# Group RMS statistics of the SSD output: squares summed on GpSimd into a reused SBUF tile, one PE column sum per group, ScalarE square root read directly from PSUM

A Trainium2 kernel in raw Bass, reviewed for correctness before it was run.

## The reference

~~~python
import jax, jax.numpy as jnp
from jax import lax
import numpy as np
D_MODEL = 1024
BATCH = 1
SEQ = 512
DEPTH = 2
N_MIXERS = 2
SSD_EXPAND = 2
D_INNER = SSD_EXPAND * D_MODEL
HEAD_DIM = 64
N_SSD_HEADS = D_INNER // HEAD_DIM
N_SSD_GROUPS = 4
HEADS_PER_GROUP = N_SSD_HEADS // N_SSD_GROUPS
D_STATE = 128
SSD_CONV = 4
CHUNK = 128
D_XBC = D_INNER + 2 * N_SSD_GROUPS * D_STATE
D_IN_PROJ = D_INNER + D_XBC + N_SSD_HEADS
DT_MIN = 1e-3
DT_MAX = 1e-1
A_MIN = 1.0
A_MAX = 16.0
POOL_WINDOWS = (2, 4, 8, 16)
N_POOL_GROUPS = len(POOL_WINDOWS)
POOL_GROUP_DIM = D_MODEL // N_POOL_GROUPS
D_FF = 2816
FFN_CONV = 3
EPS = 1e-6
kernel_name = 'hybrid_ssd_pool_convffn_trunk'
def rms_norm(x, w):
    xf = x.astype(jnp.float32)
    xf = xf * lax.rsqrt(jnp.mean(xf * xf, axis=-1, keepdims=True) + EPS)
    return (xf * w.astype(jnp.float32)).astype(x.dtype)
def causal_depthwise_conv(x, w, b):
    k = w.shape[0]
    y = lax.conv_general_dilated(x, w[:, None, :].astype(x.dtype), window_strides=(1,),
                                 padding=[(k - 1, 0)],
                                 dimension_numbers=('NWC', 'WIO', 'NWC'),
                                 feature_group_count=x.shape[-1])
    return y + b.astype(x.dtype)
def segsum_decay(a_cum):
    q = a_cum.shape[-1]
    mask = jnp.tril(jnp.ones((q, q), dtype=bool))
    diff = a_cum[..., :, None] - a_cum[..., None, :]
    return jnp.exp(jnp.where(mask, diff, -jnp.inf))
def ssd_chunked(xh, dt, a, bm, cm):
    b, l, h, p = xh.shape
    g, n = bm.shape[2], bm.shape[3]
    r = h // g
    nc = l // CHUNK
    xf = xh.astype(jnp.float32).reshape(b, nc, CHUNK, g, r, p)
    dtc = dt.reshape(b, nc, CHUNK, g, r)
    bc = bm.astype(jnp.float32).reshape(b, nc, CHUNK, g, n)
    cc = cm.astype(jnp.float32).reshape(b, nc, CHUNK, g, n)
    a_dt = jnp.moveaxis(dtc * a.reshape(g, r), 2, -1)
    a_cum = jnp.cumsum(a_dt, axis=-1)
    xdt = xf * dtc[..., None]
    decay = segsum_decay(a_cum)
    cb = jnp.einsum('bclgn,bcsgn->bcgls', cc, bc)
    y_diag = jnp.einsum('bcgls,bcgrls,bcsgrp->bclgrp', cb, decay, xdt)
    decay_to_end = jnp.exp(a_cum[..., -1:] - a_cum)
    states = jnp.einsum('bcsgn,bcgrs,bcsgrp->bcgrpn', bc, decay_to_end, xdt)
    chunk_decay = jnp.exp(a_cum[..., -1])
    def step(carry, inp):
        st, dec = inp
        return carry * dec[..., None, None] + st, carry
    h0 = jnp.zeros((b, g, r, p, n), jnp.float32)
    _, prev = lax.scan(step, h0, (jnp.moveaxis(states, 1, 0), jnp.moveaxis(chunk_decay, 1, 0)))
    prev = jnp.moveaxis(prev, 0, 1)
    y_off = jnp.einsum('bclgn,bcgrpn,bcgrl->bclgrp', cc, prev, jnp.exp(a_cum))
    return (y_diag + y_off).reshape(b, l, h, p)
def ssd_mixer(u, w_in, conv_w, conv_b, dt_bias, a_log, d_skip, norm_w, w_out):
    b, l, _ = u.shape
    zxbcdt = u @ w_in.astype(u.dtype)
    z, xbc, dt = jnp.split(zxbcdt, [D_INNER, D_INNER + D_XBC], axis=-1)
    xbc = jax.nn.silu(causal_depthwise_conv(xbc, conv_w, conv_b))
    xs, bm, cm = jnp.split(xbc, [D_INNER, D_INNER + N_SSD_GROUPS * D_STATE], axis=-1)
    xh = xs.reshape(b, l, N_SSD_HEADS, HEAD_DIM)
    bm = bm.reshape(b, l, N_SSD_GROUPS, D_STATE)
    cm = cm.reshape(b, l, N_SSD_GROUPS, D_STATE)
    dt = jax.nn.softplus(dt.astype(jnp.float32) + dt_bias.astype(jnp.float32))
    a = -jnp.exp(a_log.astype(jnp.float32))
    y = ssd_chunked(xh, dt, a, bm, cm)
    y = y + d_skip.astype(jnp.float32)[:, None] * xh.astype(jnp.float32)
    y = y.reshape(b, l, D_INNER) * jax.nn.silu(z.astype(jnp.float32))
    yg = y.reshape(b, l, N_SSD_GROUPS, D_INNER // N_SSD_GROUPS)
    yg = yg * lax.rsqrt(jnp.mean(yg * yg, axis=-1, keepdims=True) + EPS)
    y = (yg.reshape(b, l, D_INNER) * norm_w.astype(jnp.float32)).astype(u.dtype)
    return y @ w_out.astype(u.dtype)
def pool_mixer(u, w_pool, scale):
    b, l, d = u.shape
    uf = u.astype(jnp.float32)
    cs = jnp.pad(jnp.cumsum(uf, axis=1), ((0, 0), (1, 0), (0, 0)))
    pos = jnp.arange(1, l + 1, dtype=jnp.float32)[None, :, None]
    groups = []
    for k, w in enumerate(POOL_WINDOWS):
        cg = cs[..., k * POOL_GROUP_DIM:(k + 1) * POOL_GROUP_DIM]
        lagged = jnp.pad(cg, ((0, 0), (w - 1, 0), (0, 0)))[:, :l]
        mean = (cg[:, 1:] - lagged) / jnp.minimum(pos, float(w))
        groups.append(mean - uf[..., k * POOL_GROUP_DIM:(k + 1) * POOL_GROUP_DIM])
    mixed = jnp.stack(groups, axis=2)
    out = jnp.einsum('blgc,gcd->blgd', mixed, w_pool.astype(jnp.float32)).reshape(b, l, d)
    return (out * scale.astype(jnp.float32)).astype(u.dtype)
def conv_ffn(u, w_up, conv_w, conv_b, w_down):
    h = u @ w_up.astype(u.dtype)
    h = causal_depthwise_conv(h, conv_w, conv_b)
    gate, val = jnp.split(h, 2, axis=-1)
    return (jax.nn.silu(gate) * val) @ w_down.astype(u.dtype)
def setup_inputs(seed: int = 0) -> dict:
    key = jax.random.key(seed)
    ks = jax.random.split(key, 24)
    n_ssd = (DEPTH + N_MIXERS - 1) // N_MIXERS
    n_pool = DEPTH // N_MIXERS
    nrm = jax.random.normal
    x = nrm(ks[0], (BATCH, SEQ, D_MODEL), jnp.float32)
    ssd_w_in = nrm(ks[1], (n_ssd, D_MODEL, D_IN_PROJ), jnp.float32) * D_MODEL ** -0.5
    ssd_conv_w = nrm(ks[2], (n_ssd, SSD_CONV, D_XBC), jnp.float32) * SSD_CONV ** -0.5
    ssd_conv_b = nrm(ks[3], (n_ssd, D_XBC), jnp.float32) * 0.01
    u = jax.random.uniform(ks[4], (n_ssd, N_SSD_HEADS), jnp.float32)
    dt0 = jnp.exp(u * (np.log(DT_MAX) - np.log(DT_MIN)) + np.log(DT_MIN))
    ssd_dt_bias = dt0 + jnp.log(-jnp.expm1(-dt0))
    ssd_a_log = jnp.log(jax.random.uniform(ks[5], (n_ssd, N_SSD_HEADS), jnp.float32, A_MIN, A_MAX))
    ssd_d = 1.0 + 0.1 * nrm(ks[6], (n_ssd, N_SSD_HEADS), jnp.float32)
    ssd_norm_w = 1.0 + 0.1 * nrm(ks[7], (n_ssd, D_INNER), jnp.float32)
    ssd_w_out = nrm(ks[8], (n_ssd, D_INNER, D_MODEL), jnp.float32) * D_INNER ** -0.5
    pool_w = nrm(ks[9], (n_pool, N_POOL_GROUPS, POOL_GROUP_DIM, POOL_GROUP_DIM), jnp.float32) * POOL_GROUP_DIM ** -0.5
    pool_scale = 1.0 + 0.1 * nrm(ks[10], (n_pool, D_MODEL), jnp.float32)
    ffn_w_up = nrm(ks[11], (DEPTH, D_MODEL, 2 * D_FF), jnp.float32) * D_MODEL ** -0.5
    ffn_conv_w = nrm(ks[12], (DEPTH, FFN_CONV, 2 * D_FF), jnp.float32) * FFN_CONV ** -0.5
    ffn_conv_b = nrm(ks[13], (DEPTH, 2 * D_FF), jnp.float32) * 0.01
    ffn_w_down = nrm(ks[14], (DEPTH, D_FF, D_MODEL), jnp.float32) * D_FF ** -0.5
    norm_mix_pre = 1.0 + 0.1 * nrm(ks[15], (DEPTH, D_MODEL), jnp.float32)
    norm_mix_post = 1.0 + 0.1 * nrm(ks[16], (DEPTH, D_MODEL), jnp.float32)
    norm_ffn_pre = 1.0 + 0.1 * nrm(ks[17], (DEPTH, D_MODEL), jnp.float32)
    norm_ffn_post = 1.0 + 0.1 * nrm(ks[18], (DEPTH, D_MODEL), jnp.float32)
    return {'x': x, 'ssd_w_in': ssd_w_in, 'ssd_conv_w': ssd_conv_w, 'ssd_conv_b': ssd_conv_b,
            'ssd_dt_bias': ssd_dt_bias, 'ssd_a_log': ssd_a_log, 'ssd_d': ssd_d,
            'ssd_norm_w': ssd_norm_w, 'ssd_w_out': ssd_w_out, 'pool_w': pool_w,
            'pool_scale': pool_scale, 'ffn_w_up': ffn_w_up, 'ffn_conv_w': ffn_conv_w,
            'ffn_conv_b': ffn_conv_b, 'ffn_w_down': ffn_w_down, 'norm_mix_pre': norm_mix_pre,
            'norm_mix_post': norm_mix_post, 'norm_ffn_pre': norm_ffn_pre,
            'norm_ffn_post': norm_ffn_post}
def reference(x, ssd_w_in, ssd_conv_w, ssd_conv_b, ssd_dt_bias, ssd_a_log, ssd_d,
              ssd_norm_w, ssd_w_out, pool_w, pool_scale, ffn_w_up, ffn_conv_w, ffn_conv_b,
              ffn_w_down, norm_mix_pre, norm_mix_post, norm_ffn_pre, norm_ffn_post):
    for i in range(DEPTH):
        j = i // N_MIXERS
        h = rms_norm(x, norm_mix_pre[i])
        if i % N_MIXERS == 0:
            mix = ssd_mixer(h, ssd_w_in[j], ssd_conv_w[j], ssd_conv_b[j], ssd_dt_bias[j],
                            ssd_a_log[j], ssd_d[j], ssd_norm_w[j], ssd_w_out[j])
        else:
            mix = pool_mixer(h, pool_w[j], pool_scale[j])
        x = x + rms_norm(mix, norm_mix_post[i])
        f = conv_ffn(rms_norm(x, norm_ffn_pre[i]), ffn_w_up[i], ffn_conv_w[i], ffn_conv_b[i],
                     ffn_w_down[i])
        x = x + rms_norm(f, norm_ffn_post[i])
    return x
_drawn_inputs = setup_inputs
def setup_inputs(seed=0):
    import zlib
    import numpy as np
    out = dict(_drawn_inputs(seed))
    spreads = {}
    factors = {'ssd_conv_b': 4.5, 'ffn_conv_b': 5.133}
    for name, (base, spread) in spreads.items():
        noise = np.random.default_rng([zlib.crc32(name.encode()), seed]).standard_normal(out[name].shape)
        drawn = base * np.exp(spread * noise) if base else spread * noise
        out[name] = __import__('jax').numpy.asarray(drawn.astype(out[name].dtype))
    for name, factor in factors.items():
        out[name] = (out[name] * factor).astype(out[name].dtype)
    return out
~~~

## The kernel before

This version passed the check below.

Parts that the change does not touch are left out, as marked.

~~~python
from contextlib import ExitStack
import concourse.bass as bass
from concourse import mybir
F32 = mybir.dt.float32
F32R = mybir.dt.float32r
ALU = mybir.AluOpType
ACT = mybir.ActivationFunctionType
P = 128
EPS = 1e-6
POOL_WINDOWS = (2, 4, 8, 16)
EDGE = 16
def hybrid_trunk(nc, x, ssd_w_in, ssd_conv_w, ssd_conv_b, ssd_dt_bias, ssd_a_log, ssd_d, ssd_norm_w,
                 ssd_w_out, pool_w, pool_scale, ffn_w_up, ffn_conv_w, ffn_conv_b, ffn_w_down,
                 norm_mix_pre, norm_mix_post, norm_ffn_pre, norm_ffn_post, out):
    T, D = x.shape[1:]
    DB = D // P
    NCH = T // P
    HALF = T // 2
    D_INNER = ssd_w_out.shape[1]
    IB = D_INNER // P
    HEADS = ssd_a_log.shape[1]
    G = 4
    HPG = HEADS // G
    HD = D_INNER // HEADS
    D_XBC = ssd_conv_w.shape[2]
    CB = D_XBC // P
    SSD_TAPS = ssd_conv_w.shape[1]
    D_FF = ffn_w_down.shape[1]
    FB = D_FF // P
    FFN_TAPS = ffn_conv_w.shape[1]
    QPG = IB // G
    OFF = [(0, 1), (0, 2), (0, 3), (1, 2), (1, 3), (2, 3)]
    assert (T, DB, NCH, IB, HPG, HD, CB, FB) == (512, 8, 4, 16, 8, 64, 24, 22)
    SLAB = 2 * D
    BC_SLABS = (CB - IB) // 2
    X_SLABS = IB // 2
    Z_SLABS = IB // 2
    OUT_SLABS = IB // 2
    UP_SLABS = FB
    DOWN_SLABS = FB // 2
    S_BC = 0
    S_X = S_BC + BC_SLABS
    S_Z = S_X + 1
    S_OUT = S_X + X_SLABS + Z_SLABS
    S_UP = [S_OUT + OUT_SLABS, 0]
    S_DOWN = [S_UP[0] + UP_SLABS, 0]
    S_POOL = S_DOWN[0] + DOWN_SLABS
# ... lines 48 to 57 left out
    ROWS = {}
# ... lines 59 to 63 left out
    PAR_ROWS = at
    PAR_TILES = (PAR_ROWS + P - 1) // P
# ... lines 66 to 79 left out
    with ExitStack() as ctx:
        def sb(name, shape, dt=F32, scope=ctx):
            return scope.enter_context(nc.sbuf_tensor(name, shape, dt))
        def sem(name):
            return ctx.enter_context(nc.semaphore(name))
        bank = ctx.enter_context(nc.psum_tensor("bank", [P, 8, T], F32))
# ... lines 86 to 93 left out
        upper = sb("upper", [P, P])
        ones = sb("ones", [P, P])
        eps = sb("eps", [P, 1])
        tmp = sb("tmp", [P, 4, T])
        pre_b = sb("pre_b", [P, D])
        post_b = sb("post_b", [P, D])
        ss_f, rms_f, rr_f = (sb(n, [P, 4, NCH]) for n in ("ss_f", "rms_f", "rr_f"))
        ss_x, rms_x, rr_x = (sb(n, [P, 4, NCH]) for n in ("ss_x", "rms_x", "rr_x"))
        group_ms = sb("group_ms", [P, G, NCH])
        win_main = sb("win_main", [P, len(POOL_WINDOWS), P])
        win_first = sb("win_first", [P, len(POOL_WINDOWS), EDGE])
        win_carry = sb("win_carry", [P, len(POOL_WINDOWS), EDGE])
        KB = 256
        with ExitStack() as scope:
            par_rows = sb("par_rows", [P, PAR_TILES, P], scope=scope)
        mixer = ExitStack()
        xbc = sb("xbc", [P, CB, T], scope=mixer)
        with ExitStack() as scope:
            cb_diag = [sb(f"cb_diag{s}", [P, T], scope=scope) for s in range(2)]
            cb_off = [sb(f"cb_off{s}", [P, len(OFF), P], scope=scope) for s in range(2)]
            xdt = sb("xdt", [P, T], scope=scope)
            xde = sb("xde", [P, len(OFF), P], scope=scope)
            decay = sb("decay", [P, 2, 2, T], scope=scope)
            from_start = sb("from_start", [P, 2, T], scope=scope)
            gate = sb("gate", [P, T], scope=scope)
            sq = sb("sq", [P, T], scope=scope)
            group_scale = sb("group_scale", [P, T], scope=scope)
            SM = [P, NCH, HEADS]
            v_dt, e_dt, u_dt, d_dt, l_dt, z_dt = (sb(n, SM, scope=scope) for n in
                                                  ("v_dt", "e_dt", "u_dt", "d_dt", "l_dt", "z_dt"))
            dt, a_dt, a_cum, to_end, chunk_decay = (sb(n, SM, scope=scope) for n in
                                                    ("dt", "a_dt", "a_cum", "to_end", "chunk_decay"))
            end_dt = sb("end_dt", [P, len(OFF), HEADS], scope=scope)
            heads_in = sb("heads_in", [P, 3, HEADS], scope=scope)
            neg_a = sb("neg_a", [P, HEADS], scope=scope)
            d_pair = sb("d_pair", [P, IB], scope=scope)
        mixer.close()
        with ExitStack() as scope:
            sb("gap_y", [P, 32 * KB], scope=scope)
            y_hi = [sb(f"y_hi{s}", [P, 2, T], F32R, scope=scope) for s in range(2)]
            y_lo = [sb(f"y_lo{s}", [P, 2, T], F32R, scope=scope) for s in range(2)]
        with ExitStack() as scope:
            act_hi = sb("act_hi", [P, FB, T], F32R, scope=scope)
            act_lo = sb("act_lo", [P, FB, T], F32R, scope=scope)
        with ExitStack() as scope:
            wf_hi = [sb(f"wf_hi{s}", [P, SLAB], F32R, scope=scope) for s in range(2)]
            wf_lo = [sb(f"wf_lo{s}", [P, SLAB], F32R, scope=scope) for s in range(2)]
# ... lines 141 to 144 left out
            pool_scale_b = sb("pool_scale_b", [P, D], scope=scope)
        with ExitStack() as scope:
            sb("gap_dt", [P, 64 * KB], scope=scope)
            wdt_raw = sb("wdt_raw", [P, DB, HEADS], scope=scope)
            wdt_hi = sb("wdt_hi", [P, DB, HEADS], F32R, scope=scope)
            wdt_lo = sb("wdt_lo", [P, DB, HEADS], F32R, scope=scope)
        ac_dram = nc.dram_tensor("ac_dram", (HEADS, T), F32, kind="Internal").ap()
        slab_in = [sem("slab_in0"), sem("slab_in1")]
        hi_ready, lo_ready = sem("hi_ready"), sem("lo_ready")
        pool_scaled = sem("pool_scaled")
        blk_done, dt_mm, z_done = sem("blk_done"), sem("dt_mm"), sem("z_done")
        rows_used, f_done = sem("rows_used"), sem("f_done")
        consts, consts_step, win_ready = sem("consts"), sem("consts_step"), sem("win_ready")
        params_in, heads_loaded = sem("params_in"), sem("heads_loaded")
        par_T, par_ready = sem("par_T"), sem("par_ready")
        x_in = [sem(f"x_in{c}") for c in range(NCH)]
        pre_in, post_in, second_in = sem("pre_in"), sem("post_in"), sem("second_in")
        f_sq, f_rms, f_rr, t_ready, x_new = sem("f_sq"), sem("f_rms"), sem("f_rr"), sem("t_ready"), sem("x_new")
        x_sq, x_rms, x_rr, xn_ready = sem("x_sq"), sem("x_rms"), sem("x_rr"), sem("xn_ready")
        tr_done, h_hi_ready, h_ready = sem("tr_done"), sem("h_hi_ready"), sem("h_ready")
        out_stored = sem("out_stored")
        wdt_in, wdt_hi_ready, wdt_ready = sem("wdt_in"), sem("wdt_hi_ready"), sem("wdt_ready")
        dt_feat_ready, dt_T = sem("dt_feat_ready"), sem("dt_T")
        dt_vec, dt_act, cum_ready, end_ready = sem("dt_vec"), sem("dt_act"), sem("cum_ready"), sem("end_ready")
        ac_rows_mm, ac_rows_ready, ac_stored = sem("ac_rows_mm"), sem("ac_rows_ready"), sem("ac_stored")
        rows_in, fs_in = [sem("rows_in0"), sem("rows_in1")], [sem("fs_in0"), sem("fs_in1")]
        conv_tap, conv_part, conv_done, conv_silu = sem("conv_tap"), sem("conv_part"), sem("conv_done"), sem("conv_silu")
        cb_mm, diag_ready, off_ready = sem("cb_mm"), sem("diag_ready"), sem("off_ready")
        x_tok_mm, xdt_ready, xde_ready = sem("x_tok_mm"), sem("xdt_ready"), sem("xde_ready")
        diff_ready, relu_ready, exp_ready, m_ready = sem("diff_ready"), sem("relu_ready"), sem("exp_ready"), sem("m_ready")
        fs_ready, yo_mm, yd_mm, gate_ready = sem("fs_ready"), sem("yo_mm"), sem("yd_mm"), sem("gate_ready")
        y_step, y_done = sem("y_step"), sem("y_done")
        ysq_ready, sum_mm, gsum_ready = sem("ysq_ready"), sem("sum_mm"), sem("gsum_ready")
        grms_ready, grr_ready, spread_mm, gs_ready = sem("grms_ready"), sem("grr_ready"), sem("spread_mm"), sem("gs_ready")
        yn_ready, y_hi_ready, y_ready = sem("yn_ready"), sem("y_hi_ready"), sem("y_ready")
        gate_silu, u_ready, act_hi_ready, act_ready = sem("gate_silu"), sem("u_ready"), sem("act_hi_ready"), sem("act_ready")
        PRIMED = {
            "vector": [u_ready, act_ready],
        }
        def prime(eng, name):
            for s in PRIMED[name]:
                eng.sem_inc(s, 1)
        def col(name, i):
            c = ROWS[name] + i
            return par[:, c:c + 1] if isinstance(i, int) else par[:, bass.ds(c, 1)]
        def by_cols(tile):
            return tile[:].rearrange("p (k n) -> p k n", n=2 * P)
        def by_rows(tile):
            return tile[:].rearrange("p (k n) -> p k n", n=D)
        def by_group(tile):
            return tile[:].rearrange("p (g k n) -> p g k n", g=G, k=2)
        def chunked(ap, n=P):
            return ap.rearrange("p (c l) -> p c l", l=n)
        def cs(c):
            return slice(c * P, (c + 1) * P)
        ASIDE = {S_UP[0]: 0, S_UP[0] + 1: 1, S_POOL: 0}
        def w_parts(n, i=0):
            if isinstance(i, int) and n + 2 * i in ASIDE:
                return wf_hi[ASIDE[n + 2 * i]], wf_lo[ASIDE[n + 2 * i]]
            return w_hi[n % 2], w_lo[n % 2]
        def load(sp, n, source, view, i=0):
            if n >= 2:
# ... lines 207 to 229 left out
        def f_stats_act(act, u, c):
            at = 4 * u + c + 1
            act.wait_ge(f_done, at)
            act.activation(stage[:, c, :], f_view(c), ACT.Square, accum_out=ss_f[:, u, c:c + 1]).then_inc(f_sq, 1)
            act.wait_ge(f_sq, at)
            act.activation(rms_f[:, u, c:c + 1], ss_f[:, u, c:c + 1], ACT.Sqrt, bias=eps[:, 0:1],
                           scale=1.0 / D).then_inc(f_rms, 1)
        def renew_dve(dve, u, c, post, post_ready):
            at = 4 * u + c + 1
            dve.wait_ge(f_rms, at)
            dve.reciprocal(rr_f[:, u, c:c + 1], rms_f[:, u, c:c + 1]).then_inc(f_rr, 1)
            if c == 0:
                dve.wait_ge(*post_ready)
            dve.wait_ge(f_rr, at)
            dve.scalar_tensor_tensor(stage[:, c, :], f_view(c), rr_f[:, u, c:c + 1], post[:, :], ALU.mult,
                                     ALU.mult).then_inc(t_ready, 1)
            dve.wait_ge(t_ready, at)
            dve.tensor_tensor(xres[:, c, :], xres[:, c, :], stage[:, c, :], ALU.add).then_inc(x_new, 1)
        def x_stats_act(act, v, c):
            at = 4 * v + c + 1
            if v == 0:
                act.wait_ge(x_in[c], 16)
            else:
                act.wait_ge(x_new, 4 * (v - 1) + c + 1)
            act.activation(stage[:, c, :], xres[:, c, :], ACT.Square, accum_out=ss_x[:, v, c:c + 1]).then_inc(x_sq, 1)
            act.wait_ge(x_sq, at)
            act.activation(rms_x[:, v, c:c + 1], ss_x[:, v, c:c + 1], ACT.Sqrt, bias=eps[:, 0:1],
                           scale=1.0 / D).then_inc(x_rms, 1)
        def scale_dve(dve, v, c, pre, pre_ready):
            at = 4 * v + c + 1
            dve.wait_ge(x_rms, at)
            dve.reciprocal(rr_x[:, v, c:c + 1], rms_x[:, v, c:c + 1]).then_inc(x_rr, 1)
            if c == 0:
                dve.wait_ge(*pre_ready)
            dve.wait_ge(x_rr, at)
            dve.scalar_tensor_tensor(stage[:, c, :], xres[:, c, :], rr_x[:, v, c:c + 1], pre[:, :], ALU.mult,
                                     ALU.mult).then_inc(xn_ready, 1)
# ... lines 267 to 279 left out
        def features_dve(dve, v, c):
            for j in range(2):
                dve.wait_ge(h_hi_ready, 8 * v + 2 * c + j + 1)
                dve.tensor_tensor(h_lo[:, 4 * j:4 * j + 4, cs(c)], chunked(bank[:, 2 * c + j, :]),
                                  h_hi[:, 4 * j:4 * j + 4, cs(c)].bitcast(F32), ALU.subtract).then_inc(h_ready, 1)
        def first_blocks_pe(pe, v, slabs, between):
            for half in range(2):
# ... lines 287 to 302 left out
        def last_tap(act, slot, source, w, b):
            act.activation(tmp[:, slot, :], bank[:, source, :], ACT.Identity, bias=b, scale=w).then_inc(conv_tap, 1)
        def other_taps(dve, count, part, slot, source, weights):
            dve.wait_ge(conv_tap, count + 1)
            n = len(weights)
            for j, w in enumerate(weights):
                back = j + 1
                if j:
                    dve.wait_ge(conv_part, part + j)
                dve.scalar_tensor_tensor(tmp[:, slot, back:], bank[:, source, 0:T - back], w,
                                         tmp[:, slot, back:], ALU.mult, ALU.add
                                         ).then_inc(conv_part if j < n - 1 else conv_done, 1)
        X0 = CB - IB
        BC_BANK = [0, 1, 2, 3, 4, 5, 6, 1]
# ... lines 317 to 328 left out
        def tap_act(act, n):
# ... lines 330 to 332 left out
            if n >= 4:
                act.wait_ge(conv_silu, n - 3 if n < X0 + 2 else n - 1)
            last_tap(act, conv_slot(n), conv_bank(n), col("conv_w", (SSD_TAPS - 1) * CB + xbc_of(n)),
                     col("conv_b", xbc_of(n)))
        def silu_act(act, n):
            act.wait_ge(conv_done, n + 1)
            act.activation(xbc[:, xbc_of(n), :], tmp[:, conv_slot(n), :], ACT.Silu).then_inc(conv_silu, 1)
        def taps_dve(dve, n):
            other_taps(dve, n, 2 * n, conv_slot(n), conv_bank(n),
# ... lines 342 to 344 left out
        DT_STEPS = 16
        def dt_feat_act(act):
            act.wait_ge(dt_mm, 1)
            act.activation(sq[0:HEADS, :], bank[0:HEADS, 7, :], ACT.Copy).then_inc(dt_feat_ready, 1)
        def dt_chain_act(act):
            act.wait_ge(heads_loaded, 48)
            act.activation(neg_a[:, :], heads_in[:, 1, :], ACT.Exp).then_inc(dt_act, 1)
            act.wait_ge(dt_vec, 1)
            act.activation(e_dt[:], v_dt[:], ACT.Abs).then_inc(dt_act, 1)
            act.wait_ge(dt_act, 2)
            act.activation(e_dt[:], e_dt[:], ACT.Exp, scale=-1.0).then_inc(dt_act, 1)
            act.wait_ge(dt_vec, 2)
            act.activation(l_dt[:], u_dt[:], ACT.Ln).then_inc(dt_act, 1)
        def ac_rows_act(act):
            act.wait_ge(ac_rows_mm, 1)
# ... lines 360 to 426 left out
        def dt_sums_pe(pe):
# ... lines 428 to 433 left out
            pe.matmul(bank[:, 2, 0:NCH * HEADS], upper[:], rhs, start=True, stop=True)
            pe.matmul(bank[:, 3, 0:NCH * HEADS], ones[:], rhs, start=True, stop=True).then_inc(cum_ready, 1)
        X_BANK, Z_BANK, TOK_BANK, YO_BANK, YD_BANK = 1, 4, 5, 6, 7
        CB_BANK = [0, 2, 3, 3]
        CB_AT = [0, 0, 0, 2 * P]
        SPREAD_BANK = [0, 0, 0, 3]
# ... lines 440 to 452 left out
        def cb_pe(pe, g):
# ... lines 454 to 463 left out
            for c in range(NCH):
                n = T - c * P
                mm = pe.matmul(bank[:, CB_BANK[c], CB_AT[c]:CB_AT[c] + n], xbc[:, IB + g, cs(c)],
                               xbc[:, IB + G + g, c * P:T], start=True, stop=True)
            mm.then_inc(cb_mm, 1)
        def off_act(act, g):
            act.wait_ge(cb_mm, g + 1)
            if g >= 2:
                act.wait_ge(yo_mm, QPG * (g - 1))
            off = cb_off[g % 2]
            for j, (i, b, n) in enumerate(((0, 0, 3), (3, 2, 2), (5, 3, 1))):
# ... lines 475 to 483 left out
        def x_tok_pe(pe, p):
            pe.wait_ge(conv_silu, X0 + p + 1)
            if p:
                pe.wait_ge(xdt_ready, p)
                pe.wait_ge(xde_ready, 3 * p)
            for c in range(NCH):
                mm = pe.transpose(bank[:, TOK_BANK, cs(c)], xbc[:, p, cs(c)], ident[:])
            mm.then_inc(x_tok_mm, 1)
        def z_pe(pe, p):
            n = S_Z + 2 * (p // 2)
            if p % 2 == 0:
                pe.wait_ge(lo_ready, n + 1)
            if p:
                pe.wait_ge(gate_ready, p)
            block_product(pe, bank[:, Z_BANK, :], n % 2, p % 2).then_inc(z_done, 1)
        def sums_pe(pe, p):
            pe.wait_ge(ysq_ready, p + 1)
            if p < IB - QPG:
                pe.wait_ge(y_step, 3 * p + 1)
            if p == IB - QPG:
                pe.wait_ge(off_ready, 3 * G)
            elif p % QPG == 0 and p:
                pe.wait_ge(gsum_ready, p // QPG)
            for c in range(NCH):
                at = NCH * (p % QPG) + c
                mm = pe.matmul(bank[:, sum_bank(p // QPG), at:at + 1], sq[:, cs(c)], ones[:, 0:1], start=True, stop=True)
            mm.then_inc(sum_mm, 1)
        def sum_bank(g):
            return YO_BANK if g < G - 1 else 2
        def y_pe(pe, p):
            pe.wait_ge(xde_ready, 3 * (p + 1))
            if p % QPG == 0:
                pe.wait_ge(off_ready, 3 * (p // QPG + 1))
            if p:
                pe.wait_ge(y_step, 3 * (p - 1) + 1)
            for c in range(1, NCH):
                froms = [i for i, (a, b) in enumerate(OFF) if b == c]
                for i in froms:
                    mm = pe.matmul(bank[:, YO_BANK, cs(c)], xde[:, i, :], cb_off[p // QPG % 2][:, i, :],
                                   start=i == froms[0], stop=i == froms[-1])
            mm.then_inc(yo_mm, 1)
            pe.wait_ge(xdt_ready, p + 1)
            pe.wait_ge(m_ready, p + 1)
            if p:
                pe.wait_ge(y_step, 3 * (p - 1) + 2)
            for c in range(NCH):
                for h in range(2):
                    mm = pe.matmul(bank[h * HD:(h + 1) * HD, YD_BANK, cs(c)],
                                   xdt[:, c * P + h * HD:c * P + (h + 1) * HD], decay[:, p % 2, h, cs(c)],
                                   start=True, stop=True)
            mm.then_inc(yd_mm, 1)
        def spread_pe(pe, g):
            pe.wait_ge(grr_ready, g + 1)
            if g < G - 1:
                pe.wait_ge(diag_ready, 3 * (g + 2))
                pe.wait_ge(off_ready, 3 * (g + 2))
            for c in range(NCH):
                mm = pe.matmul(bank[:, SPREAD_BANK[g], cs(c)], group_ms[:, g, c:c + 1].to_broadcast([P, P]), ident[:],
                               start=True, stop=True)
            mm.then_inc(spread_mm, 1)
        def scan_pe(pe, k):
            x_tok_pe(pe, k)
            z_pe(pe, k)
            if k:
                sums_pe(pe, k - 1)
            y_pe(pe, k)
            if k % QPG == 1 and k > QPG:
                spread_pe(pe, k // QPG - 1)
            if k + 2 < IB:
                pe.wait_ge(conv_done, X0 + k + 2)
                block_pe(pe, X0 + k + 2, S_X + 2 * ((k + 2) // 2))
            else:
                s = k + 2 - IB
                pe.wait_ge(lo_ready, S_OUT + s + 1)
                pe.wait_ge(y_ready, s + 1)
                if s == 0:
                    pe.wait_ge(conv_done, CB)
                    pe.wait_ge(gs_ready, G - 1)
                out_chunk(pe, s, 0)
            if k % QPG == 2 and k < IB - QPG:
                cb_pe(pe, k // QPG + 1)
        def relu_act(act, p):
            act.wait_ge(diff_ready, p + 1)
            act.activation(decay[:, p % 2, :, :], decay[:, p % 2, :, :], ACT.Relu).then_inc(relu_ready, 1)
        def decay_act(act, p):
            relu_act(act, p)
            act.wait_ge(relu_ready, p + 1)
            act.activation(decay[:, p % 2, :, :], decay[:, p % 2, :, :], ACT.Exp, scale=-1.0).then_inc(exp_ready, 1)
            act.wait_ge(fs_in[p % 2], 32 * (p // 2 + 1))
            act.activation(from_start[:, p % 2, P:], from_start[:, p % 2, P:], ACT.Exp).then_inc(fs_ready, 1)
        def gate_act(act, p):
            act.wait_ge(z_done, p + 1)
            if p:
                act.wait_ge(y_done, p)
            act.activation(gate[:, :], bank[:, Z_BANK, :], ACT.Silu).then_inc(gate_ready, 1)
        def square_act(act, p):
            act.wait_ge(y_done, p + 1)
            if p:
                act.wait_ge(sum_mm, p)
            act.activation(sq[:, :], xbc[:, p, :], ACT.Square).then_inc(ysq_ready, 1)
        def rms_act(act, g):
            act.wait_ge(gsum_ready, g + 1)
            act.activation(group_ms[:, g, :], group_ms[:, g, :], ACT.Sqrt, bias=eps[:, 0:1],
                           scale=1.0 / (D_INNER // G)).then_inc(grms_ready, 1)
        def group_scale_act(act, g):
            act.wait_ge(spread_mm, g + 1)
            act.wait_ge(yn_ready, QPG * g)
            act.activation(group_scale[:, :], bank[:, SPREAD_BANK[g], :], ACT.Copy).then_inc(gs_ready, 1)
        def y_hi_act(act, s):
            act.wait_ge(yn_ready, 2 * s + 2)
            if s >= 2:
                act.wait_ge(rows_used, s - 1)
            else:
                act.wait_ge(cb_mm, G)
            act.activation(y_hi[s % 2][:, :, :], xbc[:, 2 * s:2 * s + 2, :], ACT.Copy).then_inc(y_hi_ready, 1)
        def scan_act(act, k):
            n = S_X + 2 + k
# ... lines 601 to 606 left out
            if k + 1 < IB:
                decay_act(act, k + 1)
            if k % QPG == QPG - 1 and k < IB - 1:
                off_act(act, k // QPG + 1)
            if k % 2 == 1:
                split_hi(act, n, 0, (z_done, k + 1))
            if k + 1 < IB:
                silu_act(act, X0 + k + 1)
            gate_act(act, k)
            if k % QPG == 0 and k:
                rms_act(act, k // QPG - 1)
            if k % QPG == 1 and k > QPG:
                group_scale_act(act, k // QPG - 1)
# ... lines 620 to 637 left out
        def x_dt_dve(dve, p):
# ... lines 639 to 646 left out
            if p:
                dve.wait_ge(yo_mm, p)
            else:
                dve.wait_ge(end_ready, 4)
            for c, i, n in ((0, 0, 3), (1, 3, 2), (2, 5, 1)):
# ... lines 652 to 655 left out
        def y_off_dve(dve, p):
            dve.wait_ge(fs_ready, p + 1)
            dve.wait_ge(yo_mm, p + 1)
            dve.tensor_tensor(tmp[:, 3, P:], bank[:, YO_BANK, P:], from_start[:, p % 2, P:],
                              ALU.mult).then_inc(y_step, 1)
        def y_dve(dve, p):
            dve.wait_ge(yd_mm, p + 1)
            dve.scalar_tensor_tensor(tmp[:, 2, :], xbc[:, p, :], d_pair[:, p:p + 1], bank[:, YD_BANK, :],
                                     ALU.mult, ALU.add).then_inc(y_step, 1)
            dve.wait_ge(y_step, 3 * p + 2)
            dve.tensor_tensor(tmp[:, 2, P:], tmp[:, 2, P:], tmp[:, 3, P:], ALU.add).then_inc(y_step, 1)
            dve.wait_ge(y_step, 3 * p + 3)
            dve.wait_ge(gate_ready, p + 1)
            dve.tensor_tensor(xbc[:, p, :], tmp[:, 2, :], gate[:, :], ALU.mult).then_inc(y_done, 1)
        def gsum_dve(dve, g):
            dve.wait_ge(sum_mm, QPG * (g + 1))
            dve.tensor_reduce(group_ms[:, g, :], bank[:, sum_bank(g), 0:QPG * NCH].rearrange("p (q c) -> p c q", c=NCH),
                              mybir.AxisListType.X, ALU.add).then_inc(gsum_ready, 1)
        def grr_dve(dve, g):
            dve.wait_ge(grms_ready, g + 1)
            dve.reciprocal(group_ms[:, g, :], group_ms[:, g, :]).then_inc(grr_ready, 1)
        def norm_dve(dve, p):
            dve.wait_ge(gs_ready, p // QPG + 1)
            dve.wait_ge(ysq_ready, p + 1)
            dve.scalar_tensor_tensor(xbc[:, p, :], xbc[:, p, :], col("ssd_norm", p), group_scale[:, :], ALU.mult,
                                     ALU.mult).then_inc(yn_ready, 1)
        def y_lo_dve(dve, s):
            dve.wait_ge(y_hi_ready, s + 1)
            dve.tensor_tensor(y_lo[s % 2][:, :, :], xbc[:, 2 * s:2 * s + 2, :], y_hi[s % 2][:, :, :].bitcast(F32),
                              ALU.subtract).then_inc(y_ready, 1)
        def scan_dve(dve, k):
            n, q, g = S_X + 2 + k, k % QPG, k // QPG
            if k + 1 < IB:
                diff_dve(dve, k + 1)
            x_dt_dve(dve, k)
            if q == QPG - 1 and k < IB - 1:
                diag_dve(dve, g + 1)
            if k % 2 == 0:
                split_lo(dve, n)
            if k + 1 < IB:
                taps_dve(dve, X0 + k + 1)
            if q == 1 and g:
                grr_dve(dve, g - 1)
            if k + 1 < IB:
                mask_dve(dve, k + 1)
            y_off_dve(dve, k)
            if q == 0 and g:
                gsum_dve(dve, g - 1)
            if k % 2 == 1:
                split_lo(dve, n)
            y_dve(dve, k)
            for p in range(IB):
                if k == [QPG * (p // QPG) + 6, QPG * (p // QPG) + 7, QPG * (p // QPG) + 8, QPG * (p // QPG) + 8][p % QPG]:
                    norm_dve(dve, p)
            if k == IB - 3:
                y_lo_dve(dve, 0)
            if k == IB - 2:
                y_lo_dve(dve, 1)
        def rows_chunk(pe, n, xs, c, first=False, last=False, between=None):
            wh, wl = (by_rows(t) for t in w_parts(n))
            for k, (xh, xl) in enumerate(xs):
                for x, w, start, stop in ((xh, wh, first and k == 0, False), (xh, wl, False, False),
                                          (xl, wh, False, last and k == 1)):
                    for j in range(2):
                        mm = pe.matmul(bank[:, 2 * c + j, :], x[:, cs(c)], w[:, k, j * T:(j + 1) * T],
                                       start=start, stop=stop)
                if between is not None and k == 0:
                    between()
            return mm
        def first_rows(pe, n, xs, banks_read):
            for c in range(NCH):
                if c == 2:
                    pe.wait_ge(*banks_read)
                mm = rows_chunk(pe, n, xs, c, first=True)
            mm.then_inc(rows_used, 1)
        def next_rows(pe, n, xs):
# ... lines 732 to 734 left out
        def last_rows(pe, n, xs, ready, chunk0=None, chunk1=None):
# ... lines 736 to 739 left out
            for c in range(2):
                rows_chunk(pe, n + 1, xs[1], c, last=True).then_inc(f_done, 1)
            rows_chunk(pe, n, xs[0], 2)
            rows_chunk(pe, n + 1, xs[1], 2, last=True).then_inc(f_done, 1)
            if chunk0 is not None:
                chunk0()
            rows_chunk(pe, n, xs[0], 3)
            rows_chunk(pe, n + 1, xs[1], 3, last=True, between=chunk1).then_inc(f_done, 1)
        def out_xs(s):
            return [(y_hi[s % 2][:, k, :], y_lo[s % 2][:, k, :]) for k in range(2)]
        def out_chunk(pe, s, c):
            return rows_chunk(pe, S_OUT + s, out_xs(s), c, first=s == 0)
        def out_open_pe(pe):
            pe.wait_ge(y_step, 3 * IB - 1)
            out_chunk(pe, 0, 3)
            sums_pe(pe, IB - 1)
            pe.wait_ge(gate_ready, IB)
            out_chunk(pe, 0, 2)
            spread_pe(pe, G - 1)
            out_chunk(pe, 1, 3)
            pe.wait_ge(gs_ready, G)
            out_chunk(pe, 0, 1).then_inc(rows_used, 1)
            out_chunk(pe, 1, 2)
            out_chunk(pe, 1, 1).then_inc(rows_used, 1)
        def out_pe(pe):
            for s in range(2, OUT_SLABS - 1):
                pe.wait_ge(lo_ready, S_OUT + s + 1)
                pe.wait_ge(y_ready, s + 1)
                if s < OUT_SLABS - 2:
                    next_rows(pe, S_OUT + s, out_xs(s))
                else:
                    last_rows(pe, S_OUT + s, [out_xs(s), out_xs(s + 1)], (y_ready, OUT_SLABS),
                              lambda: transposes_pe(pe, 1, 0), lambda: transposes_pe(pe, 1, 1))
        def down_xs(s):
            return [(act_hi[:, 2 * s + k, :], act_lo[:, 2 * s + k, :]) for k in range(2)]
        def down_pe(pe, l, chunk0=None, chunk1=None):
            for s in range(DOWN_SLABS - 1):
# ... lines 777 to 779 left out
                if s == 0:
                    first_rows(pe, n, down_xs(0), (conv_done, CONV0[l] + 2 * FB))
                elif s < DOWN_SLABS - 2:
                    next_rows(pe, n, down_xs(s))
                else:
                    last_rows(pe, n, [down_xs(s), down_xs(s + 1)], (act_ready, 1 + FB * l + FB), chunk0, chunk1)
        CONV0 = [CB, CB + 2 * FB]
# ... lines 787 to 957 left out
        @block.gpsimd
        def _(pool):
            n = [0]
            def step(ins):
                n[0] += 1
                ins.then_inc(consts_step, 1)
                pool.wait_ge(consts_step, n[0])
            pool.memset(par_rows[:, PAR_TILES - 1, :], 0.0).then_inc(consts, 1)
            pool.memset(eps[:], EPS).then_inc(consts, 1)
            step(pool.memset(ident[:], 0.0))
            pool.affine_select(out=ident[:], in_=ident[:], compare_op=ALU.not_equal, fill=1.0, base=0,
                               pattern=[[-1, P]], channel_multiplier=1).then_inc(consts, 1)
            step(pool.memset(ones[:], 1.0))
            pool.affine_select(out=upper[:], in_=ones[:], compare_op=ALU.is_ge, fill=0.0, base=0,
                               pattern=[[1, P]], channel_multiplier=-1).then_inc(consts, 1)
            pool.wait_ge(consts, 4)
            for g, w in enumerate(POOL_WINDOWS):
                step(pool.memset(win_main[:, g, :], 1.0 / w))
                step(pool.memset(win_first[:, g, :], 1.0 / w))
                step(pool.memset(win_carry[:, g, :], 1.0 / w))
                for t in range(w - 1):
                    step(pool.memset(win_first[:, g, t:t + 1], 1.0 / (t + 1)))
                for tile, n_t in ((win_main, P), (win_first, EDGE)):
                    step(pool.affine_select(out=tile[:, g, :], in_=tile[:, g, :], compare_op=ALU.is_ge, fill=0.0,
                                            base=0, pattern=[[1, n_t]], channel_multiplier=-1))
                    step(pool.affine_select(out=tile[:, g, :], in_=tile[:, g, :], compare_op=ALU.is_ge, fill=0.0,
                                            base=w - 1, pattern=[[-1, n_t]], channel_multiplier=1))
                    step(pool.tensor_tensor(tile[:, g, :], tile[:, g, :], ident[:, 0:n_t], ALU.subtract))
                step(pool.affine_select(out=win_carry[:, g, :], in_=win_carry[:, g, :], compare_op=ALU.is_ge,
                                        fill=0.0, base=-(P + 1 - w), pattern=[[-1, EDGE]], channel_multiplier=1))
            pool.sem_inc(win_ready, 1)
        @block.tensor
        def _(pe):
            pe.wait_ge(consts, 4)
            transposes_pe(pe, 0, 0)
            transposes_pe(pe, 0, 1)
            pe.wait_ge(params_in, 16 * len(par_pieces))
            for t in range(PAR_TILES):
                mm = pe.transpose(bank[:, 7, cs(t)], par_rows[:, t, :], ident[:])
            mm.then_inc(par_T, 1)
            first_blocks_pe(pe, 0, S_BC, {(0, 1): 2, (1, 1): 3})
            dt_product_pe(pe)
            for n in range(4, X0):
                block_pe(pe, n, S_BC + n // 2)
# ... lines 1002 to 1017 left out
            up_pe(pe, 0, 1)
            with pe.Fori(2, UP_SLABS // 2) as i:
                up_pe(pe, 0, i)
            down_pe(pe, 0, lambda: pool_mix_pe(pe, 0))
# ... lines 1022 to 1145 left out
        def _(dve):
# ... lines 1147 to 1173 left out
            end_factors_dve(dve)
            taps_dve(dve, 6)
            taps_dve(dve, 7)
            split_lo(dve, S_Z)
            diag_dve(dve, 0)
            diff_dve(dve, 0)
            taps_dve(dve, X0)
            mask_dve(dve, 0)
            for k in range(IB):
                scan_dve(dve, k)
            norm_dve(dve, 10)
            norm_dve(dve, 11)
            gsum_dve(dve, G - 1)
            grr_dve(dve, G - 1)
            for p in range(IB - QPG, IB):
                norm_dve(dve, p)
            for s in range(2, OUT_SLABS):
                y_lo_dve(dve, s)
                split_lo(dve, S_OUT + s)
            split_lo(dve, S_UP[0])
            split_lo(dve, S_UP[0] + 1)
            renew_dve(dve, 0, 0, post_b, mix_post0)
            renew_dve(dve, 0, 1, post_b, mix_post0)
            scale_dve(dve, 1, 0, pre_b, ffn_pre0)
            scale_dve(dve, 1, 1, pre_b, ffn_pre0)
# ... lines 1199 to 1207 left out
            up_dve(dve, 0, 1)
            with dve.Fori(2, UP_SLABS // 2) as i:
                up_dve(dve, 0, i)
            for s in range(1, DOWN_SLABS):
# ... lines 1212 to 1248 left out
_OUTPUT = (1, 512, 1024)
_INPUTS = ["x", "ssd_w_in", "ssd_conv_w", "ssd_conv_b", "ssd_dt_bias", "ssd_a_log", "ssd_d", "ssd_norm_w",
           "ssd_w_out", "pool_w", "pool_scale", "ffn_w_up", "ffn_conv_w", "ffn_conv_b", "ffn_w_down",
           "norm_mix_pre", "norm_mix_post", "norm_ffn_pre", "norm_ffn_post"]
def kernel(**inputs):
# ... lines 1254 to 1258 left out
    for name in _INPUTS:
        a = np.ascontiguousarray(inputs[name])
        arrays[f"in_{name}"] = a
        args.append(nc.dram_tensor(f"in_{name}", a.shape, mybir.dt.from_np(a.dtype), kind="ExternalInput").ap())
    args.append(nc.dram_tensor("result", _OUTPUT, F32, kind="ExternalOutput").ap())
# ... lines 1264 to 1266 left out
~~~

## The change

The per-block column sums of squares, one PE pass for each of the 16 inner blocks plus a VectorE reduce per group, are replaced by a running sum. ScalarE writes the first square of each group into `sq_sum`, GpSimd adds the following squares, and PE reduces over partitions once per group. The last group feeds `sq` as a second accumulated matmul so its final square skips the GpSimd add. ScalarE then takes the root straight from PSUM, and `sq_sum` reuses the space of the four softplus temporaries, so no SBUF is added.

~~~diff
--- before.py
+++ after.py
@@ -118,10 +118,12 @@
             gate = sb("gate", [P, T], scope=scope)
             sq = sb("sq", [P, T], scope=scope)
             group_scale = sb("group_scale", [P, T], scope=scope)
             SM = [P, NCH, HEADS]
-            v_dt, e_dt, u_dt, d_dt, l_dt, z_dt = (sb(n, SM, scope=scope) for n in
-                                                  ("v_dt", "e_dt", "u_dt", "d_dt", "l_dt", "z_dt"))
+            with ExitStack() as softplus:
+                v_dt, e_dt, u_dt, d_dt = (sb(n, SM, scope=softplus) for n in ("v_dt", "e_dt", "u_dt", "d_dt"))
+            sq_sum = sb("sq_sum", [P, T], scope=scope)
+            l_dt, z_dt = (sb(n, SM, scope=scope) for n in ("l_dt", "z_dt"))
             dt, a_dt, a_cum, to_end, chunk_decay = (sb(n, SM, scope=scope) for n in
                                                     ("dt", "a_dt", "a_cum", "to_end", "chunk_decay"))
             end_dt = sb("end_dt", [P, len(OFF), HEADS], scope=scope)
             heads_in = sb("heads_in", [P, 3, HEADS], scope=scope)
@@ -173,9 +175,9 @@
         x_tok_mm, xdt_ready, xde_ready = sem("x_tok_mm"), sem("xdt_ready"), sem("xde_ready")
         diff_ready, relu_ready, exp_ready, m_ready = sem("diff_ready"), sem("relu_ready"), sem("exp_ready"), sem("m_ready")
         fs_ready, yo_mm, yd_mm, gate_ready = sem("fs_ready"), sem("yo_mm"), sem("yd_mm"), sem("gate_ready")
         y_step, y_done = sem("y_step"), sem("y_done")
-        ysq_ready, sum_mm, gsum_ready = sem("ysq_ready"), sem("sum_mm"), sem("gsum_ready")
+        ysq_ready, ysq_added, sum_mm = sem("ysq_ready"), sem("ysq_added"), sem("sum_mm")
         grms_ready, grr_ready, spread_mm, gs_ready = sem("grms_ready"), sem("grr_ready"), sem("spread_mm"), sem("gs_ready")
         yn_ready, y_hi_ready, y_ready = sem("yn_ready"), sem("y_hi_ready"), sem("y_ready")
         gate_silu, u_ready, act_hi_ready, act_ready = sem("gate_silu"), sem("u_ready"), sem("act_hi_ready"), sem("act_ready")
         PRIMED = {
@@ -495,19 +497,25 @@
                 pe.wait_ge(lo_ready, n + 1)
             if p:
                 pe.wait_ge(gate_ready, p)
             block_product(pe, bank[:, Z_BANK, :], n % 2, p % 2).then_inc(z_done, 1)
-        def sums_pe(pe, p):
-            pe.wait_ge(ysq_ready, p + 1)
-            if p < IB - QPG:
+        def squares_added(p):
+            return (QPG - 1) * (p // QPG) + max(p % QPG - 1, 0)
+        def sums_pe(pe, g):
+            p = QPG * g + QPG - 1
+            if g < G - 1:
+                pe.wait_ge(ysq_added, squares_added(p + 1))
                 pe.wait_ge(y_step, 3 * p + 1)
-            if p == IB - QPG:
+                parts = [sq_sum]
+            else:
+                pe.wait_ge(ysq_added, squares_added(p))
+                pe.wait_ge(ysq_ready, p + 1)
                 pe.wait_ge(off_ready, 3 * G)
-            elif p % QPG == 0 and p:
-                pe.wait_ge(gsum_ready, p // QPG)
+                parts = [sq_sum, sq]
             for c in range(NCH):
-                at = NCH * (p % QPG) + c
-                mm = pe.matmul(bank[:, sum_bank(p // QPG), at:at + 1], sq[:, cs(c)], ones[:, 0:1], start=True, stop=True)
+                for part in parts:
+                    mm = pe.matmul(bank[:, sum_bank(g), c:c + 1], part[:, cs(c)], ones[:, 0:1],
+                                   start=part is parts[0], stop=part is parts[-1])
             mm.then_inc(sum_mm, 1)
         def sum_bank(g):
             return YO_BANK if g < G - 1 else 2
         def y_pe(pe, p):
@@ -515,8 +523,10 @@
             if p % QPG == 0:
                 pe.wait_ge(off_ready, 3 * (p // QPG + 1))
             if p:
                 pe.wait_ge(y_step, 3 * (p - 1) + 1)
+            if p % QPG == 1 and p > QPG:
+                pe.wait_ge(grms_ready, p // QPG)
             for c in range(1, NCH):
                 froms = [i for i, (a, b) in enumerate(OFF) if b == c]
                 for i in froms:
                     mm = pe.matmul(bank[:, YO_BANK, cs(c)], xde[:, i, :], cb_off[p // QPG % 2][:, i, :],
@@ -543,10 +553,10 @@
             mm.then_inc(spread_mm, 1)
         def scan_pe(pe, k):
             x_tok_pe(pe, k)
             z_pe(pe, k)
-            if k:
-                sums_pe(pe, k - 1)
+            if k % QPG == 0 and k:
+                sums_pe(pe, k // QPG - 1)
             y_pe(pe, k)
             if k % QPG == 1 and k > QPG:
                 spread_pe(pe, k // QPG - 1)
             if k + 2 < IB:
@@ -577,14 +587,26 @@
                 act.wait_ge(y_done, p)
             act.activation(gate[:, :], bank[:, Z_BANK, :], ACT.Silu).then_inc(gate_ready, 1)
         def square_act(act, p):
             act.wait_ge(y_done, p + 1)
-            if p:
-                act.wait_ge(sum_mm, p)
-            act.activation(sq[:, :], xbc[:, p, :], ACT.Square).then_inc(ysq_ready, 1)
+            if p % QPG == 0:
+                if p:
+                    act.wait_ge(sum_mm, p // QPG)
+                act.activation(sq_sum[:, :], xbc[:, p, :], ACT.Square).then_inc(ysq_ready, 1)
+            else:
+                if p > 1:
+                    act.wait_ge(ysq_added, squares_added(p))
+                act.activation(sq[:, :], xbc[:, p, :], ACT.Square).then_inc(ysq_ready, 1)
+        def add_squares_pool(pool, p):
+            pool.wait_ge(ysq_ready, p + 1)
+            if squares_added(p):
+                pool.wait_ge(ysq_added, squares_added(p))
+            pool.tensor_tensor(sq_sum[:, :], sq_sum[:, :], sq[:, :], ALU.add).then_inc(ysq_added, 1)
         def rms_act(act, g):
-            act.wait_ge(gsum_ready, g + 1)
-            act.activation(group_ms[:, g, :], group_ms[:, g, :], ACT.Sqrt, bias=eps[:, 0:1],
+            act.wait_ge(sum_mm, g + 1)
+            if g < G - 1:
+                act.wait_ge(yo_mm, QPG * (g + 1) + 1)
+            act.activation(group_ms[:, g, :], bank[:, sum_bank(g), 0:NCH], ACT.Sqrt, bias=eps[:, 0:1],
                            scale=1.0 / (D_INNER // G)).then_inc(grms_ready, 1)
         def group_scale_act(act, g):
             act.wait_ge(spread_mm, g + 1)
             act.wait_ge(yn_ready, QPG * g)
@@ -666,12 +688,8 @@
             dve.tensor_tensor(tmp[:, 2, P:], tmp[:, 2, P:], tmp[:, 3, P:], ALU.add).then_inc(y_step, 1)
             dve.wait_ge(y_step, 3 * p + 3)
             dve.wait_ge(gate_ready, p + 1)
             dve.tensor_tensor(xbc[:, p, :], tmp[:, 2, :], gate[:, :], ALU.mult).then_inc(y_done, 1)
-        def gsum_dve(dve, g):
-            dve.wait_ge(sum_mm, QPG * (g + 1))
-            dve.tensor_reduce(group_ms[:, g, :], bank[:, sum_bank(g), 0:QPG * NCH].rearrange("p (q c) -> p c q", c=NCH),
-                              mybir.AxisListType.X, ALU.add).then_inc(gsum_ready, 1)
         def grr_dve(dve, g):
             dve.wait_ge(grms_ready, g + 1)
             dve.reciprocal(group_ms[:, g, :], group_ms[:, g, :]).then_inc(grr_ready, 1)
         def norm_dve(dve, p):
@@ -698,10 +716,8 @@
                 grr_dve(dve, g - 1)
             if k + 1 < IB:
                 mask_dve(dve, k + 1)
             y_off_dve(dve, k)
-            if q == 0 and g:
-                gsum_dve(dve, g - 1)
             if k % 2 == 1:
                 split_lo(dve, n)
             y_dve(dve, k)
             for p in range(IB):
@@ -751,9 +767,9 @@
             return rows_chunk(pe, S_OUT + s, out_xs(s), c, first=s == 0)
         def out_open_pe(pe):
             pe.wait_ge(y_step, 3 * IB - 1)
             out_chunk(pe, 0, 3)
-            sums_pe(pe, IB - 1)
+            sums_pe(pe, G - 1)
             pe.wait_ge(gate_ready, IB)
             out_chunk(pe, 0, 2)
             spread_pe(pe, G - 1)
             out_chunk(pe, 1, 3)
@@ -985,8 +1001,11 @@
                     step(pool.tensor_tensor(tile[:, g, :], tile[:, g, :], ident[:, 0:n_t], ALU.subtract))
                 step(pool.affine_select(out=win_carry[:, g, :], in_=win_carry[:, g, :], compare_op=ALU.is_ge,
                                         fill=0.0, base=-(P + 1 - w), pattern=[[-1, EDGE]], channel_multiplier=1))
             pool.sem_inc(win_ready, 1)
+            for p in range(IB - 1):
+                if p % QPG:
+                    add_squares_pool(pool, p)
         @block.tensor
         def _(pe):
             pe.wait_ge(consts, 4)
             transposes_pe(pe, 0, 0)
@@ -1182,9 +1201,8 @@
             for k in range(IB):
                 scan_dve(dve, k)
             norm_dve(dve, 10)
             norm_dve(dve, 11)
-            gsum_dve(dve, G - 1)
             grr_dve(dve, G - 1)
             for p in range(IB - QPG, IB):
                 norm_dve(dve, p)
             for s in range(2, OUT_SLABS):
~~~

## The check

The check is the build for the chip, then a run in the instruction-level simulator with its race detector on. The run must end, and the outputs must be finite and agree with the reference within bounds. The ways it can end:

A. it passes
B. a data race: two accesses to the same memory (SBUF, PSUM or DRAM) that nothing orders, a PSUM bank conflict among them
C. a semaphore race: a wait that different increments can meet, or an increment or clear that is not ordered with a wait and can change what the wait sees
D. deadlock or hang: instructions wait on each other for ever, whether the build finds the cycle, the simulator stops, or the run times out
E. NaN or inf turns up in an output or on the way
F. wrong values: finite, but they differ from the reference by more than the check allows
G. a read of memory that was never written or still holds another tile's data, or an access out of bounds
H. the build refuses the kernel: no space, an operand or instruction that the hardware rules do not allow, or a check of the builder such as low-precision accumulation
I. the chip stops the program with an error

## The review, before the run

**SBUF placement.** `SM` is 4×32 floats, so `v_dt`, `e_dt`, `u_dt` and `d_dt` fill 4×128 = 512 floats, exactly one `[P, T]` tile. `sq_sum` takes their place, and `l_dt` and later tiles keep their addresses. The first write, `square_act(0)`, waits `y_done` 1, which comes after the whole dt chain on VectorE (`end_ready` gates `x_dt_dve(0)`). The later `act_lo` overlay is ordered through `sum_mm`, `grms_ready` and the output projection. Safe.

**`squares_added`.** For p = 1..8 it gives 0, 1, 2, 3, 3, 4, 5, 6. GpSimd adds p = 1,2,3,5,6,7,9,10,11,13,14, eleven in all, and `squares_added(15)` = 9+2 = 11. The last `sums_pe` wait is therefore reachable and not early.

**`sq`.** ACT writes it, and GpSimd reads it after `ysq_ready` p+1. ACT rewrites it only after `ysq_added >= squares_added(p)`: p=2 needs 1, p=5 needs 3, p=15 needs 11. The final PE read waits `ysq_ready` 16. Safe.

**`sq_sum`.** ACT restarts it at p = 4, 8, 12 after `sum_mm` p//4. PE had waited for all 3g adds before that. GpSimd's own chain waits on `ysq_added`. Safe.

**PE accumulation.** In the last group each column opens with `sq_sum` and closes with `sq` before the next column starts. The next `start` clears only bits of finished columns. The scale 1/512 is right and the `[P, 4]` shapes agree. Numerics are an equivalent fp32 sum.

**Deadlock.** `y_pe(5)` waits `grms_ready` 1. `rms_act(0)` needs `sum_mm` 1 and `yo_mm` 5, both from `scan_pe(4)`. `gate_act(4)`, `silu_act(X0 + 5)` and `decay_act(5)` need PE work only up to `scan_pe(4)`. The same holds at 9 and 13. GpSimd has no other work after `win_ready`. No cycle found.

**PSUM bank 6, PE against ACT.** `sums_pe(g)` writes columns 0..3 after `y_step` 3p+1. `y_pe(4g+4)` writes columns 128 and up. `rms_act(g)` waits `yo_mm` 4g+5, and the next write, `y_pe(4g+5)`, waits `grms_ready`. Ordered.

**PSUM bank 6, ACT against DVE.** This place deserves the least trust. The old `gsum_dve` read the sums on VectorE right after `y_off_dve`, so one engine made both reads. Now ScalarE reads `bank[:, sum_bank(g), 0:NCH]` while VectorE reads `bank[:, YO_BANK, P:]`.

Take g = 0. `rms_act(0)` is released by `yo_mm` 5, and `y_off_dve(4)` is released by the same `yo_mm` 5 plus `fs_ready` 5, which came from `decay_act(4)` earlier.

- ACT to DVE: nothing that VectorE waits on before `y_off_dve(4)` comes after `rms_act(0)`. `mask_dve(5)` needs at most the exp of `decay_act(5)`. `grr_dve(0)` comes only in `scan_dve(5)`.
- DVE to ACT: the `y_step` of `y_off_dve(4)` is not waited for by `rms_act`. `gate_act(4)` needs only `y_done` 4. `square_act(4)` needs `gate_ready` 5 by way of `y_done` 5, and nothing stands between `gate_act` and `rms_act`.

The two reads are therefore unordered, in the same bank and all four quadrants, at k = 4, 8 and 12. Disjoint columns do not help. The Trainium skill's page "PSUM — Partial Sum Buffer" counts two engines on one bank and quadrant as a collision, with reads against reads included.

The rest of the kernel appears to respect this rule. Tap, feature and norm reads by ACT and DVE are chained. The `enumerate` index in `off_act` looks like a per-bank handshake with `diag_dve`, though its body is not shown. The open question is whether the race detector counts a read-read pair. For g = 3 the sums sit in bank 2, which VectorE no longer reads at that point, so that group is safe.

**Removed semaphore.** Every visible use of `gsum_ready` is gone. A leftover in the omitted code would stop the build, but that is unlikely.

Chances: A 0.34, B 0.57, C 0.01, D 0.03, E 0.01, F 0.02, G 0.01, H 0.01, I 0.00.

Forecast: B

## The result

The version failed with a data race.

~~~text
PsumBankConflict: PSUM bank conflict (core 0): Activation READ(bank) and the earlier DVE READ(bank) both use PSUM bank 6, partitions 0-31, and nothing orders them: the earlier instruction is DVE instruction #146 and engine Activation is only synchronized with DVE instructions through #144. Two engines may not access one 2048-byte PSUM bank within the same 32-partition quadrant at the same time, reads included and whether or not their bytes overlap (here partitions 0-127 on DVE and 0-127 on Activation): the bank is one single-ported RAM per partition and the hardware does not arbitrate. On trn2 the NEFF runs to completion and NRT reports TRAINIUM_NC_ERROR_TYPE_PSUM_COLLISION (NRT_EXEC_COMPLETED_WITH_ERR, code 1004), a colliding read can return corrupted data and a colliding Activation or DVE write is mostly dropped; measured for every pairing of a PE write, an Activation read or write and a DVE read or write in one block, clean across quadrants and across banks. Order the two with a semaphore wait, or put them on different banks. (neuron-cc's scheduler fences such pairs, in a pass concourse does not run; Tile serializes the accesses to each PSUM bank.)
Prior Instruction I-6217 : DVE TensorTensor wait:S[yo_mm]>=5 out=[dt.float32@tmp_set+1664:[[2048, 128], [1, 384]]] in=[dt.float32@bank_set+3200:[[4096, 128], [1, 384]], dt.float32@from_start_set+128:[[1024, 128], [1, 384]]] op=AluOpType.mult  update:S[y_step]++1
Current Instruction I-5050 : ACT Activation wait:S[yo_mm]>=5 out=[dt.float32@group_ms_set:[[16, 128], [1, 4]]] in=[dt.float32@bank_set+3072:[[4096, 128], [1, 4]], dt.float32@eps_set:[[1, 128], [1, 1]], 0.001953125, 0] func=ActivationFunctionType.Sqrt  update:S[grms_ready]++1
~~~

## The repair

A later version passed the same check. Against the failing version:

~~~diff
--- before.py
+++ after.py
@@ -598,19 +598,19 @@
                 act.activation(sq[:, :], xbc[:, p, :], ACT.Square).then_inc(ysq_ready, 1)
         def add_squares_pool(pool, p):
             pool.wait_ge(ysq_ready, p + 1)
             if squares_added(p):
                 pool.wait_ge(ysq_added, squares_added(p))
             pool.tensor_tensor(sq_sum[:, :], sq_sum[:, :], sq[:, :], ALU.add).then_inc(ysq_added, 1)
         def rms_act(act, g):
             act.wait_ge(sum_mm, g + 1)
             if g < G - 1:
-                act.wait_ge(yo_mm, QPG * (g + 1) + 1)
+                act.wait_ge(y_step, 3 * QPG * (g + 1) + 1)
             act.activation(group_ms[:, g, :], bank[:, sum_bank(g), 0:NCH], ACT.Sqrt, bias=eps[:, 0:1],
                            scale=1.0 / (D_INNER // G)).then_inc(grms_ready, 1)
         def group_scale_act(act, g):
             act.wait_ge(spread_mm, g + 1)
             act.wait_ge(yn_ready, QPG * g)
             act.activation(group_scale[:, :], bank[:, SPREAD_BANK[g], :], ACT.Copy).then_inc(gs_ready, 1)
         def y_hi_act(act, s):
             act.wait_ge(yn_ready, 2 * s + 2)
             if s >= 2:
~~~

## Why

**The fault.** The change moved the readout of the group sums from VectorE to ScalarE. `rms_act` now reads `bank[:, sum_bank(g), 0:NCH]`, and for g < G - 1 `sum_bank(g)` is `YO_BANK`, bank 6. VectorE still reads that bank in `y_off_dve`, as `bank[:, YO_BANK, P:]`.

**The tool's two instructions.** With 512 floats per bank, element 3072 is column 0 of bank 6 and element 3200 is column 128. The ScalarE read of four elements at 3072 is `rms_act`. Offset 0 in `group_ms` and `yo_mm` >= 5 (4·1+1) make it g = 0. The VectorE read of 384 elements at 3200 with `wait:S[yo_mm]>=5` is `y_off_dve(p)` with p + 1 = 5, so p = 4. All 128 partitions take part on both sides.

**Why nothing orders them.** Both reads are released by the increment that `y_pe(4)` makes.

- In `scan_act(4)`, ScalarE's last visible tie to VectorE before `rms_act(0)` is `silu_act(act, X0 + k + 1)`, which waits for `conv_done` from `taps_dve(X0 + 5)`. The wait in `gate_act(4)` for `y_done` 4 is older.
- In `scan_dve(4)`, `mask_dve(5)` and then `y_off_dve(4)` come after those taps. In the code shown, ScalarE waits for nothing that either of them signals before `rms_act(0)`.
- In the other direction, VectorE first waits for `grms_ready` in `grr_dve(0)`, in `scan_dve(5)`, after the read.

This fits the tool's "only synchronized with DVE instructions through #144" for a conflict with #146, if `mask_dve` is a single instruction and separate waits are not counted. Its body is left out, so that detail is not settled.

The new `yo_mm` wait keeps ScalarE's read away from the PE writes of `y_pe(4)`. It does nothing about VectorE's read of the same product. Before the change, `gsum_dve` stood after `y_off_dve` in VectorE's own stream, so one engine made both reads.

**The repair.** One line changes: `act.wait_ge(y_step, 3 * QPG * (g + 1) + 1)`. VectorE raises `y_step` three times a trip, and `y_off_dve(p)` makes it 3p + 1. For g = 0 the wait is 13, which is `y_off_dve(4)`; for g = 1 and 2 it is 25 and 37, trips 8 and 12. ScalarE now reads only after VectorE's read has finished.

The dropped PE wait is still covered, because `y_off_dve(4)` itself waits for `yo_mm` 5. VectorE's next read of bank 6, `y_off_dve(5)`, needs `yo_mm` 6 from `y_pe(5)`. That call waits with `pe.wait_ge(grms_ready, p // QPG)`, so it follows the square root. Both sides are closed by real semaphores, so this cures the race rather than hiding it.

**What has no part in it.** `sq_sum`, `squares_added`, the GpSimd adds, the two-part matmul of the last group and the placement over the softplus tiles are unchanged by the repair. For g = 3 the sums lie in bank 2, outside this conflict.

**What is not settled.** The report names trip 4 only. By the same count trips 8 and 12 had the same gap, but no run shows it. Whether any output would have been wrong is not shown either.

## On a chip

Yes, it could do harm on a chip: the Trainium skill's page "PSUM — Partial Sum Buffer" records ScalarE and VectorE reads of one bank and quadrant raising `PSUM_COLLISION`, with colliding readers mostly getting wrong data, and the tool message names the same error and says that a colliding read can return corrupted data. Both reads are released by the same `yo_mm` increment, so an overlap is possible, but whether it occurs in a given run depends on when the two engines arrive, and no chip run is shown.

## The review in hindsight

The review found the fault and forecast the right letter. The deciding step was to go beyond PE against ACT, which it had just cleared, and ask about the third engine on bank 6: "`rms_act(0)` is released by `yo_mm` 5, and `y_off_dve(4)` is released by the same `yo_mm` 5". It then looked for an order in each direction and found none. The tool names exactly these two instructions.

It kept 0.34 for a pass because it was unsure whether "the race detector counts a read-read pair". The page it cited already counts read against read as a collision, and the tool did too.

One tie was left unstated: `silu_act(act, X0 + 5)` in `scan_act(4)`, through `conv_done`, brings ScalarE up to the taps of `scan_dve(4)`, later than the `y_done` 4 it mentioned. This does not alter the conclusion, since `y_off_dve(4)` comes after those taps.

## What to carry to other kernels

When a PSUM readout moves from one engine to another, list every other access to that bank again: two reads that were safe in one engine's stream can become a conflict once they sit on two engines with nothing to order them, even on disjoint columns. A shared wait on the producer orders each reader after the write but not the readers against each other. Make the later reader wait on the earlier reader's own completion count, then check that the next access to the bank waits for the later reader in turn.
